# A change to a kernel

A Trainium2 kernel in raw Bass. Each change is traced through the code before it is run; then its result is given, and at the end why.

## The inputs

From the reference program:

~~~python
D_MODEL = 1024
BATCH = 1
SEQ = 1024
DEPTH = 2
DEC_BATCH = 1
DEC_SEQ = 1024
PAST_LEN = 128
N_MIXERS = 2
HEAD_DIM = 64
N_HEADS_A = 16
DILATIONS = ((128, 1), (512, 4), (2048, 16))
N_DIL = len(DILATIONS)
DIL_BLOCK_Q = 64
N_BUCKETS = 32
T5_MAX_DISTANCE = 1024
N_HEADS_B = 16
GRID_W = 64
NA_KH = 8
NA_KW = 16
NA_COL_BLOCK = 16
NA_KEY_COLS = NA_COL_BLOCK + NA_KW
N_GROUPS = 4
EXPERTS_PER_GROUP = 8
N_EXPERTS = N_GROUPS * EXPERTS_PER_GROUP
TOP_K = 2
D_EXPERT = 512
ALPHA = (2 * DEPTH) ** 0.25
BETA = (8 * DEPTH) ** -0.25
N_A_LAYERS = (DEPTH + 1) // 2
N_B_LAYERS = DEPTH // 2
LN_EPS = 1e-5
NEG_INF = -1e30
kernel_name = "hybrid_dilated_neighbourhood_hmoe_encoder"
_drawn_inputs = setup_inputs
def setup_inputs(seed: int = 0) -> dict:
    key = jax.random.key(seed)
    ks = jax.random.split(key, 17)
    f32 = jnp.float32
    def nrm(k, shape, scale):
        return jax.random.normal(k, shape, f32) * scale
    da = N_HEADS_A * HEAD_DIM
    db = N_HEADS_B * HEAD_DIM
    return {
        "x_prompt": nrm(ks[0], (BATCH, SEQ, D_MODEL), 1.0),
        "x_sample": nrm(ks[1], (DEC_BATCH, DEC_SEQ, D_MODEL), 1.0),
        "t5_table": nrm(ks[2], (N_BUCKETS, N_HEADS_A), 0.5),
        "w_qkv_a": nrm(ks[3], (N_A_LAYERS, D_MODEL, N_DIL * 3 * da), D_MODEL ** -0.5),
        "w_o_a": nrm(ks[4], (N_A_LAYERS, da, D_MODEL), BETA * da ** -0.5),
        "w_qkv_b": nrm(ks[5], (N_B_LAYERS, D_MODEL, 3 * db), D_MODEL ** -0.5),
        "w_o_b": nrm(ks[6], (N_B_LAYERS, db, D_MODEL), BETA * db ** -0.5),
        "rpb_b": nrm(ks[7], (N_B_LAYERS, N_HEADS_B, 2 * NA_KH - 1, 2 * NA_KW - 1), 0.5),
        "ln_g": 1.0 + nrm(ks[8], (DEPTH, 2, D_MODEL), 0.02),
        "ln_b": nrm(ks[9], (DEPTH, 2, D_MODEL), 0.02),
        "w_rg": nrm(ks[10], (DEPTH, D_MODEL, N_GROUPS), D_MODEL ** -0.5),
        "b_rg": nrm(ks[11], (DEPTH, N_GROUPS), 0.01),
        "w_re": nrm(ks[12], (DEPTH, D_MODEL, N_EXPERTS), D_MODEL ** -0.5),
        "b_re": nrm(ks[13], (DEPTH, N_EXPERTS), 0.01),
        "w1": nrm(ks[14], (DEPTH, N_EXPERTS, D_MODEL, D_EXPERT), D_MODEL ** -0.5),
        "w3": nrm(ks[15], (DEPTH, N_EXPERTS, D_MODEL, D_EXPERT), D_MODEL ** -0.5),
        "w2": nrm(ks[16], (DEPTH, N_EXPERTS, D_EXPERT, D_MODEL), BETA * D_EXPERT ** -0.5),
    }
def setup_inputs(seed=0):
    import zlib
    import numpy as np
    out = dict(_drawn_inputs(seed))
    spreads = {}
    factors = {'t5_table': 2.685, 'b_rg': 7.175, 'b_re': 6.652}
    for name, (base, spread) in spreads.items():
        noise = np.random.default_rng([zlib.crc32(name.encode()), seed]).standard_normal(out[name].shape)
        drawn = base * np.exp(spread * noise) if base else spread * noise
        out[name] = __import__('jax').numpy.asarray(drawn.astype(out[name].dtype))
    for name, factor in factors.items():
        out[name] = (out[name] * factor).astype(out[name].dtype)
    return out
~~~

## The kernel

This version passes the check below. Parts that the changes do not touch are left out, as marked.

~~~python
from contextlib import ExitStack, contextmanager
import math
import numpy as np
import concourse.bass as bass
from concourse import mybir
F32 = mybir.dt.float32
F32R = mybir.dt.float32r
BF16 = mybir.dt.bfloat16
I32 = mybir.dt.int32
U32 = mybir.dt.uint32
ALU = mybir.AluOpType
ACT = mybir.ActivationFunctionType
AX = mybir.AxisListType
P = 128
D = 1024
KC = D // P
# ... lines 17 to 19 left out
TILES = TOKENS // P
SEQ_TILES = SEQ // P
HALF = 512
HEADS = 16
HD = 64
PAIRS = HEADS // 2
# ... lines 26 to 35 left out
N_GROUPS = 4
# ... lines 37 to 41 left out
ALPHA = (2 * DEPTH) ** 0.25
# ... lines 43 to 84 left out
    cols = (kc[None] >= start[:, None]) & (kc[None] < start[:, None] + NA_KW)
    edge = np.where(cols, 0.0, NEG).astype(np.float32)
    t = np.arange(IN_TN) + IN_T0
    rows = (t[None] >= row[:, None] - NA_KH // 2) & (t[None] < row[:, None] + NA_KH // 2)
# ... lines 89 to 93 left out
        lo = min(max(2 * i - NA_KH // 2, 0), GRID_H - NA_KH)
        hi = min(max(2 * i + 1 - NA_KH // 2, 0), GRID_H - NA_KH) + NA_KH
# ... lines 96 to 122 left out
        self.x1 = dram("x1", (TOKENS, D))
# ... lines 124 to 129 left out
    def sem(name):
        taken.append(nc.alloc_semaphore(f"{tag}_{name}"))
        return taken[-1]
# ... lines 133 to 135 left out
def project_qkv(nc, tag, x, w, ident, classes, qT, kT, v, clear=(), bias=None):
    with ExitStack() as ctx:
        def sb(name, shape, dt=F32):
            return ctx.enter_context(nc.sbuf_tensor(f"{tag}_{name}", shape, dt))
        sem = ctx.enter_context(phase_semaphores(nc, tag))
        n_g = len(classes)
# ... lines 142 to 144 left out
        W_PARTS = 4
        WK = KC // W_PARTS
# ... lines 147 to 151 left out
        w_raw = sb("w_raw", [P, 2, KC, HALF])
# ... lines 153 to 155 left out
        ps_x = ctx.enter_context(nc.psum_tensor(f"{tag}_ps_x", [P, 2, 4, P], F32))
        ps_out = ctx.enter_context(nc.psum_tensor(f"{tag}_ps_out", [P, BANKS, HALF], F32))
        x_loaded = [sem(f"x_loaded{i}") for i in range(X_BUFS)]
        w_loaded = [sem(f"w_loaded{i}") for i in range(2)]
# ... lines 160 to 257 left out
                def load_x(i):
                    if i >= X_BUFS:
                        sp.wait_ge(x_turned, 2 * (i - X_BUFS) + 2)
                    sp.dma_start(x_rows[:, i % X_BUFS, :], x[bass.ts(i, P), :]).then_inc(x_loaded[i % X_BUFS], 16)
# ... lines 262 to 285 left out
                def turn(i):
                    pe.wait_ge(x_loaded[i % X_BUFS], 16 * (i // X_BUFS + 1))
                    for h in range(2):
                        if i >= 1:
                            pe.wait_ge(x_lo_done, 2 * (i - 1) + h + 1)
                        for k in range(4):
                            done = pe.transpose(ps_x[:, h, k, :], x_rows[:, i % X_BUFS, bass.ts(4 * h + k, P)],
                                                ident[:])
                        done.then_inc(x_turned, 1)
# ... lines 295 to 417 left out
        self.rows = ctx.enter_context(nc.sbuf_tensor("bias_rows_sb", [HEADS, N_ROW], F32))
        self.scratch, self.rpb, self.c_edge, self.c_inner = scratch, rpb, c_edge, c_inner
def bias_rows(nc, t5_table, c_bucket, rows):
    with ExitStack() as ctx:
        sem = ctx.enter_context(phase_semaphores(nc, "br"))
        table = ctx.enter_context(nc.sbuf_tensor("br_table", [N_BUCKETS + 1, HEADS], F32))
        select = ctx.enter_context(nc.sbuf_tensor("br_select", [N_BUCKETS + 1, N_ROW], F32))
        ps = ctx.enter_context(nc.psum_tensor("br_ps", [P, N_DIL, REL_ROW], F32))
# ... lines 426 to 445 left out
def dilated_attention(nc, ident, scratch):
# ... lines 447 to 462 left out
    with ExitStack() as ctx:
        def sb(name, shape, dt=F32):
            return ctx.enter_context(nc.sbuf_tensor(f"da_{name}", shape, dt))
        sem = ctx.enter_context(phase_semaphores(nc, "da"))
# ... lines 467 to 473 left out
        rows = sb("rows", [P, 2, JOBS, OROW])
        ps_s = ctx.enter_context(nc.psum_tensor("da_ps_s", [P, 4, 2, KEYS], F32))
        ps_t = ctx.enter_context(nc.psum_tensor("da_ps_t", [P, 2, 4, P], F32))
        ps_o = ctx.enter_context(nc.psum_tensor("da_ps_o", [P, 2, HALF], F32))
        padded = sem("padded")
# ... lines 479 to 482 left out
        exped = sem("exped")
# ... lines 484 to 486 left out
        stepped = sem("stepped")
# ... lines 488 to 492 left out
        with nc.Block() as block:
# ... lines 494 to 549 left out
            def _(pe):
                def scores(j):
# ... lines 552 to 557 left out
                    for head in range(2):
                        done = pe.matmul(ps_s[:, j % 4, head, 0:job["nk"]],
# ... lines 560 to 562 left out
                def transposes(j):
# ... lines 564 to 568 left out
                    for head in range(2):
                        for c in range(nc_):
                            done = pe.transpose(ps_t[:, j % 2, head * nc_ + c, :],
                                                prob[:, j % 2, head, bass.ts(c, P)], ident[:])
                    done.then_inc(turned, 1)
                def outputs(j):
# ... lines 575 to 579 left out
                    for head in range(2):
                        for c in range(nc_):
                            done = pe.matmul(ps_o[:, j % 2, bass.ts(head, V_COLS)], probT[:, j % 2, head * nc_ + c, :],
# ... lines 583 to 595 left out
            def _(dve):
                dve.memset(q_one[0:HD, :, :, 1, :], 0.0).then_inc(q_zeroed, 1)
                dve.memset(q_one[HD:P, :, :, 0, :], 0.0).then_inc(q_zeroed, 1)
                def add_bias(j):
# ... lines 600 to 606 left out
                    if j >= 3:
                        dve.wait_ge(exped, 2 * (j - 3) + 2)
                    dve.sem_inc(stepped, 1)
                    nk, col = job["nk"], job["bias"]
                    for head in range(2):
                        dve.tensor_tensor_reduce(
                            minus_s[:, j % 3, head, 0:nk], ps_s[:, j % 4, head, 0:nk],
                            bias[:, s, head, col:col + nk], -1.0, BIG, ALU.add, ALU.min,
                            rows[:, s, n, LOW + head:LOW + head + 1]).then_inc(biased, 1)
                def place(j):
# ... lines 617 to 619 left out
                    dve.tensor_copy(rows[:, u % 2, n, 0:LOW].rearrange("p (h x) -> p h x", h=2), own
# ... lines 621 to 628 left out
            def _(act):
                def store(u, g):
                    act.wait_ge(placed, u * JOBS + (g + 1) * SEQ_TILES)
                    for dst, src in out_rows(u, g):
                        act.dma_start(dst, src).then_inc(stored[u % 2], 16)
                def exps(j):
                    u, n, job = work[j]
                    for head in range(2):
# ... lines 637 to 639 left out
                        act.activation(prob[:, j % 2, head, 0:job["nk"]], minus_s[:, j % 3, head, 0:job["nk"]],
                                       ACT.Exp, bias=rows[:, u % 2, n, LOW + head:LOW + head + 1], scale=-1.0
                                       ).then_inc(exped, 1)
                def copy(j):
                    u, n, job = work[j]
                    act.wait_ge(turned, j + 1)
                    if j >= 2:
                        act.wait_ge(summed, j - 1)
                    m = 2 * job["nk"] // P
                    act.activation(probT[:, j % 2, 0:m, :], ps_t[:, j % 2, 0:m, :], ACT.Copy
                                   ).then_inc(turned_sb, 1)
                for j in range(ALL):
                    exps(j)
                    if j >= 1:
                        copy(j - 1)
                    if j >= SEQ_TILES + 5 and (j - 5) % SEQ_TILES == 0:
                        store(*divmod((j - 5) // SEQ_TILES - 1, N_DIL))
                copy(ALL - 1)
# ... lines 658 to 695 stand in the diff
        br = sb("br", [P, N_LOGITS])
        gain_sb = sb("gain", [P, D])
        shift_sb = sb("shift", [P, D])
# ... lines 699 to 711 stand in the diff
        stats = sb("stats", [P, 2, 6])
# ... lines 713 to 967 stand in the diff
            return ctx.enter_context(nc.sbuf_tensor(f"{tag}_{name}", shape, dt))
        self.logits = sb("logits", [P, TILES, N_GROUPS + N_EXPERTS])
        self.gates = sb("gates", [P, TILES, TOP_K])
        self.slots = sb("slots", [P, TILES, TOP_K], U32)
        self.table = sb("table", [1, 6, BLOCKS + 1], I32)
        (self.PACK, self.TOTAL, self.SIDE, self.FETCH, self.AHEAD, self.AFTER) = range(6)
def route_tokens(nc, tag, routing, c_iota, c_before, scratch):
    with ExitStack() as ctx:
        def sb(name, shape, dt=F32):
            return ctx.enter_context(nc.sbuf_tensor(f"{tag}_{name}", shape, dt))
        sem = ctx.enter_context(phase_semaphores(nc, tag))
        T, G, E, B = TILES, N_GROUPS, N_EXPERTS, BLOCKS + 1
        RING = 4
        iota = sb("iota", [P, B])
        before = sb("before", [P, P])
        ones = sb("ones", [P, P])
        rows = sb("rows", [P, RING, D])
        one = {n: sb(n, [P, T]) for n in ("g_max", "g_sum", "g_prob", "g_at", "max1", "at1", "max2", "at2", "gap",
                                          "gap_exp", "both", "share", "slot1", "slot2")}
        g_shift, g_exp, g_rank, g_one = (sb(n, [P, T, G]) for n in ("g_shift", "g_exp", "g_rank", "g_one"))
        masked, rank, one1, one2, both, base, picked = (sb(n, [P, T, E]) for n in (
            "masked", "rank", "one1", "one2", "chosen", "base", "picked"))
        totals, resets, running = (sb(n, [P, E, T]) for n in ("totals", "resets", "running"))
        steps = sb("steps", [P, MAX_BLOCKS_OF_ONE])
# ... lines 992 to 994 left out
        expert, change, used, new, count, side, fetch, ahead, after, none, pack = (sb(n, [1, B]) for n in (
            "expert", "change", "used", "new", "count", "side", "fetch", "ahead", "after", "none", "pack"))
        ps_before = ctx.enter_context(nc.psum_tensor(f"{tag}_ps_before", [P, T, E], F32))
        ps_total = ctx.enter_context(nc.psum_tensor(f"{tag}_ps_total", [P, T, E], F32))
        const_loaded = sem("const_loaded")
        chain = sem("chain")
        shifted = sem("shifted")
        exped = sem("exped")
# ... lines 1003 to 1007 left out
        logits, gates = routing.logits, routing.gates
# ... lines 1009 to 1014 left out
        with nc.Block() as block:
            @block.sync
            def _(sp):
                sp.dma_start(iota[:], c_iota).then_inc(const_loaded, 16)
                sp.dma_start(before[:], c_before).then_inc(const_loaded, 16)
# ... lines 1020 to 1025 left out
            def _(pool):
                pool.wait_ge(placed, 1)
                for t in range(TILES):
                    pool.wait_ge(rows_loaded[t % RING], 16 * (t // RING + 1))
                    for k in range(TOP_K):
                        pool.indirect_dma_start(
                            out=scratch.xs, out_offset=bass.IndirectOffsetOnAxis(
                                ap=routing.slots[:, t, k:k + 1], axis=0),
                            in_=rows[:, t % RING, :], in_offset=None).then_inc(scattered[t % RING], 16)
                for i in range(RING):
                    pool.wait_ge(scattered[i], 16 * TOP_K * (TILES // RING))
            @block.tensor
            def _(pe):
                pe.wait_ge(const_loaded, 32)
# ... lines 1040 to 1082 left out
                dve.tensor_tensor(o["gap"], o["max2"], o["max1"], ALU.subtract).then_inc(shifted, 1)
# ... lines 1084 to 1134 left out
def experts(nc, tag, routing, w1, w3, w2, ident, scratch):
    with ExitStack() as ctx:
        def sb(name, shape, dt=F32):
            return ctx.enter_context(nc.sbuf_tensor(f"{tag}_{name}", shape, dt))
        def ps(name, shape):
            return ctx.enter_context(nc.psum_tensor(f"{tag}_{name}", shape, F32))
        sem = ctx.enter_context(phase_semaphores(nc, tag))
        FC = D_EXPERT // P
# ... lines 1143 to 1156 left out
        ps_x = ps("ps_x", [P, 2, 4, P])
        ps_gate = ps("ps_gate", [P, D_EXPERT])
        ps_up = ps("ps_up", [P, D_EXPERT])
        ps_h = ps("ps_h", [P, FC, P])
# ... lines 1161 to 1163 left out
        x_loaded = sem("x_loaded")
# ... lines 1165 to 1191 left out
        def over_blocks(eng, body, start=1):
# ... lines 1193 to 1201 left out
                def load_x(b):
                    sp.wait_ge(x_turned, 2 * b + 2)
                    sp.dma_start(x_row[:], scratch.xs[bass.ds(b * P, P), :]).then_inc(x_loaded, 16)
# ... lines 1205 to 1248 left out
                def turn_x(b):
                    pe.wait_ge(x_loaded, 16 * b + 16)
                    for h in range(2):
                        if not first(b):
                            pe.wait_ge(x_lo, 2 * b + h - 1)
                        for k in range(4):
                            done = pe.transpose(ps_x[:, h, k, :], x_row[:, bass.ts(4 * h + k, P)], ident[:])
                        done.then_inc(x_turned, 1)
# ... lines 1257 to 1436 left out
        def sb(name, shape, dt=F32):
            return ctx.enter_context(nc.sbuf_tensor(f"{tag}_{name}", shape, dt))
        sem = ctx.enter_context(phase_semaphores(nc, tag))
        gain_sb = sb("gain", [P, D])
        shift_sb = sb("shift", [P, D])
        x1 = sb("x1", [P, RING, D])
# ... lines 1443 to 1445 left out
        stats = sb("stats", [P, 2, 6])
        mean_var = sb("mean_var", [P, 2, 2])
        power = sb("power", [P, 1])
        guess = sb("guess", [P, 2, 1])
        check, fix, rstd = (sb(n, [P, 1]) for n in ("check", "fix", "rstd"))
        centred = sb("centred", [P, D])
        x2 = sb("x2", [P, 2, D])
        ps_r = ctx.enter_context(nc.psum_tensor(f"{tag}_ps_r", [P, SETS, 2, HALF], F32))
        const_loaded = sem("const_loaded")
        x1_loaded = [sem(f"x1_loaded{i}") for i in range(RING)]
        gathered = [sem(f"gathered{i}") for i in range(RING)]
        ready = sem("ready")
        alphas_done = sem("alphas_done")
        weighted = sem("weighted")
        summed = sem("summed")
        halves = sem("halves")
        aggregated = sem("aggregated")
        var_done = sem("var_done")
        guessed = sem("guessed")
        checked = sem("checked")
        fixed = sem("fixed")
        rooted = sem("rooted")
        gained = sem("gained")
        done_rows = sem("done_rows")
        stepped = sem("stepped")
# ... lines 1471 to 1538 left out
                def measure(t):
                    u = t % 2
                    for h in range(2):
                        dve.wait_ge(summed, 2 * t + h + 1)
                        dve.bn_stats(stats[:, h, :], ps_r[:, t % SETS, h, :]).then_inc(halves, 1)
                    dve.wait_ge(halves, 2 * t + 2)
                    dve.sem_inc(stepped, 1)
                    dve.bn_aggr(mean_var[:, u, :], stats[:]).then_inc(aggregated, 1)
                    dve.wait_ge(aggregated, t + 1)
                    dve.tensor_scalar(mean_var[:, u, 1:2], mean_var[:, u, 1:2], LN_EPS, None, ALU.add
                                      ).then_inc(var_done, 1)
# ... lines 1550 to 1582 left out
        for head in range(2):
# ... lines 1584 to 1586 left out
        def sb(name, shape, dt=F32):
            return ctx.enter_context(nc.sbuf_tensor(f"ga_{name}", shape, dt))
        sem = ctx.enter_context(phase_semaphores(nc, "ga"))
# ... lines 1590 to 1596 left out
        rows = sb("rows", [P, 2, SEQ_TILES, OROW])
        ps_s = ctx.enter_context(nc.psum_tensor("ga_ps_s", [P, 2, 2, HALF], F32))
        ps_t = ctx.enter_context(nc.psum_tensor("ga_ps_t", [P, 2, 4, P], F32))
        ps_o = ctx.enter_context(nc.psum_tensor("ga_ps_o", [P, 2, HALF], F32))
# ... lines 1601 to 1604 left out
        stepped = sem("stepped")
        exped = sem("exped")
# ... lines 1607 to 1716 left out
                def store(u):
                    hp, s = units[u]
                    act.wait_ge(placed, (u + 1) * JOBS)
                    act.dma_start(scratch.o[0, bass.ts(s, SEQ), bass.ts(hp, OROW)].rearrange(
                        "(t p) n -> p t n", p=P), rows[:, s]).then_inc(stored[s], 16)
# ... lines 1722 to 1754 left out
    scratch = Scratch(nc)
    with nc.sbuf_tensor("ident", [P, P], F32) as ident:
# ... lines 1757 to 1792 left out
~~~

## The check

Each version is built for the chip and then run in the instruction-level simulator with its race detector on. The run must end, and the outputs must be finite and agree with the reference within bounds. A version can fail by a data race, a semaphore race, a deadlock, NaN or inf, wrong values, a read of memory that it has not written, or a refusal by the build. The simulator fills memory that was never written with NaN and refuses most reads of bytes that still belong to an earlier tile.

## Change 1, to the kernel above

~~~diff
--- before.py
+++ after.py
@@ -658,38 +658,23 @@
                 store(len(units) - 1, N_DIL - 1)
                 for i in range(2):
                     act.wait_ge(stored[i], 16 * N_STORE * PAIRS)
-def staged(eng, count, steps):
-    most = max(lag for lag, _ in steps)
-    first = most + (count - most) % 2
-    def turn(n):
-        for lag, fn in steps:
-            if 0 <= n - lag < count:
-                fn(n - lag, (n - lag) % 2)
-    for n in range(first):
-        turn(n)
-    with eng.Fori(0, (count - first) // 2) as i:
-        for w in range(2):
-            for lag, fn in steps:
-                fn(2 * i + (first + w - lag), (first + w - lag) % 2)
-    for n in range(count, count + most):
-        turn(n)
-def rounds(t, u):
-    return t // 2 + 1 if isinstance(t, int) else (t - u) // 2 + 1
 def first(t):
     return isinstance(t, int) and t == 0
 def row_broadcast(row):
     return bass.AP(row.tensor, row.offset, [[0, P], [1, row.shape[-1]]])
 def merge_and_norm(nc, tag, n_g, x, w_o, gain, shift, w_rg, b_rg, w_re, b_re, ident, logits, scratch):
     N_LOGITS = N_GROUPS + N_EXPERTS
-    MIX = 5 if n_g > 1 else 1
-    NORM = 8
+    W_PARTS = 4
+    WK = KC // W_PARTS
+    H_BANKS = 3
+    AHEAD = 3
     with ExitStack() as ctx:
         def sb(name, shape, dt=F32):
             return ctx.enter_context(nc.sbuf_tensor(f"{tag}_{name}", shape, dt))
         def ps(name, shape):
             return ctx.enter_context(nc.psum_tensor(f"{tag}_{name}", shape, F32))
         sem = ctx.enter_context(phase_semaphores(nc, tag))
-        w_raw = sb("w_raw", [P, 2, D])
+        w_raw = sb("w_raw", [P, KC, D])
         wo_hi = sb("wo_hi", [P, KC, D], F32R)
         wo_lo = sb("wo_lo", [P, KC, D], F32R)
         wr = sb("wr", [P, KC, P])
@@ -699,13 +684,10 @@
         o_in = sb("o_in", [P, 2, n_g, PAIRS * OROW])
         x_in = sb("x_in", [P, 2, D])
         low = sb("low", [P, HEADS])
-        gap = sb("gap", [P, n_g, HEADS])
-        part = sb("part", [P, n_g, HEADS])
-        mass = sb("mass", [P, n_g, HEADS])
+        gap, part, mass, weight = (sb(n, [P, n_g, HEADS]) for n in ("gap", "part", "mass", "weight"))
         total = sb("total", [P, HEADS])
         inverse = sb("inverse", [P, HEADS])
-        weight = sb("weight", [P, n_g, HEADS])
-        merged = sb("merged", [P, D])
+        merged = sb("merged", [P, 2, D])
         oT_hi = sb("oT_hi", [P, 2, KC, P], F32R)
         oT_lo = sb("oT_lo", [P, 2, KC, P], F32R)
         res = sb("res", [P, D])
@@ -713,255 +695,318 @@
         mean_var = sb("mean_var", [P, 2, 2])
         power = sb("power", [P, 1])
         guess = sb("guess", [P, 2, 1])
-        check = sb("check", [P, 1])
-        fix = sb("fix", [P, 1])
-        rstd = sb("rstd", [P, 1])
+        check, fix, rstd = (sb(n, [P, 1]) for n in ("check", "fix", "rstd"))
+        centred = sb("centred", [P, D])
         x1 = sb("x1", [P, 2, D])
         x1T = sb("x1T", [P, KC, P])
         ps_o = ps("ps_o", [P, 2, 4, P])
         ps_x = ps("ps_x", [P, 2, 4, P])
-        ps_h = ps("ps_h", [P, 2, HALF])
+        ps_h = ps("ps_h", [P, H_BANKS, HALF])
         ps_l = ps("ps_l", [P, P])
-        w_loaded = [sem(f"w_loaded{i}") for i in range(2)]
-        const_loaded = sem("const_loaded")
+        w_loaded = [sem(f"w_loaded{i}") for i in range(W_PARTS)]
+        norm_loaded, route_loaded = sem("norm_loaded"), sem("route_loaded")
         o_loaded = [sem(f"o_loaded{i}") for i in range(2)]
         x_loaded = [sem(f"x_loaded{i}") for i in range(2)]
-        padded = sem("padded")
-        wo_hi_done = sem("wo_hi_done")
-        wo_lo_done = sem("wo_lo_done")
-        mix = sem("mix")
-        small = sem("small")
-        stepped = sem("stepped")
-        outer = sem("outer")
-        exped = sem("exped")
-        middle = sem("middle")
-        merges = sem("merges")
-        o_turned = sem("o_turned")
-        o_hi = sem("o_hi")
-        o_lo = sem("o_lo")
-        projected = sem("projected")
-        added = sem("added")
-        normed = sem("normed")
-        guessed = sem("guessed")
-        x1_done = sem("x1_done")
-        scaled = sem("scaled")
-        x1_turned = sem("x1_turned")
-        x1T_done = sem("x1T_done")
-        routed = sem("routed")
-        logits_done = sem("logits_done")
         x1_stored = [sem(f"x1_stored{i}") for i in range(2)]
+        (padded, ready, wo_hi_done, wo_lo_done, lowest, gapped, exped, massed, totalled, inverted, weighted, scaled,
+         middle, outer, merges, o_turned, o_hi, o_lo, projected, added, halves, stepped, aggregated, var_done, guessed,
+         checked, gained, fixed, rooted, x1_done, x1_turned, x1T_done, routed, logits_done) = (sem(n) for n in (
+             "padded", "ready", "wo_hi_done", "wo_lo_done", "lowest", "gapped", "exped", "massed", "totalled",
+             "inverted", "weighted", "scaled", "middle", "outer", "merges", "o_turned", "o_hi", "o_lo", "projected",
+             "added", "halves", "stepped", "aggregated", "var_done", "guessed", "checked", "gained", "fixed", "rooted",
+             "x1_done", "x1_turned", "x1T_done", "routed", "logits_done"))
         def heads(slot, g):
             return o_in[:, slot, g].rearrange("p (a h d) -> p a h d", a=PAIRS, h=2)[:, :, :, 0:HD]
         def stat(slot, which):
             at = (LOW, HD)[which]
             return o_in[:, slot].rearrange("p g (a n) -> p g a n", n=OROW)[:, :, :, at:at + 2]
+        def by_pair(w):
+            return w.rearrange("p (a h) -> p a h", h=2)
+        def by_branch(w):
+            return w.rearrange("p g (a h) -> p g a h", h=2)
         def spread(w):
-            return w.rearrange("p (a h) -> p a h", h=2).unsqueeze(3).to_broadcast([P, PAIRS, 2, HD])
+            return by_pair(w).unsqueeze(3).to_broadcast([P, PAIRS, 2, HD])
         with nc.Block() as block:
             @block.sync
             def _(sp):
-                sp.dma_start(gain_sb[:], row_broadcast(gain)).then_inc(const_loaded, 16)
-                sp.dma_start(shift_sb[:], row_broadcast(shift)).then_inc(const_loaded, 16)
-                sp.dma_start(br[:, 0:N_GROUPS], row_broadcast(b_rg)).then_inc(const_loaded, 16)
-                sp.dma_start(br[:, N_GROUPS:], row_broadcast(b_re)).then_inc(const_loaded, 16)
-                sp.wait_ge(padded, 1)
-                sp.dma_start(wr[:, :, 0:N_GROUPS], w_rg.rearrange("(k p) n -> p k n", p=P)).then_inc(const_loaded, 16)
-                sp.dma_start(wr[:, :, N_GROUPS:N_LOGITS], w_re.rearrange("(k p) n -> p k n", p=P)
-                             ).then_inc(const_loaded, 16)
-                for k in range(KC):
-                    if k >= 2:
-                        sp.wait_ge(wo_lo_done, k - 1)
-                    sp.dma_start(w_raw[:, k % 2, :], w_o[bass.ts(k, P), :]).then_inc(w_loaded[k % 2], 16)
-                def load(t, u):
-                    sp.wait_ge(merges, t + 1)
-                    sp.dma_start(o_in[:, u], scratch.o[0:n_g, bass.ts(t, P), :].rearrange("g p n -> p g n")
-                                 ).then_inc(o_loaded[u], 16)
-                    sp.wait_ge(added, 2 * t + 2)
-                    sp.dma_start(x_in[:, u], x[bass.ts(t, P), :]).then_inc(x_loaded[u], 16)
-                staged(sp, TILES, [(0, load)])
+                def load_o(t):
+                    if t >= 2:
+                        sp.wait_ge(merges, t - 1)
+                    sp.dma_start(o_in[:, t % 2], scratch.o[0:n_g, bass.ts(t, P), :].rearrange("g p n -> p g n")
+                                 ).then_inc(o_loaded[t % 2], 16)
+                def load_x(t):
+                    if t >= 2:
+                        sp.wait_ge(added, 2 * (t - 2) + 2)
+                    sp.dma_start(x_in[:, t % 2], x[bass.ts(t, P), :]).then_inc(x_loaded[t % 2], 16)
+                load_o(0)
+                for i in range(W_PARTS):
+                    sp.dma_start(w_raw[:, WK * i:WK * i + WK, :],
+                                 w_o[WK * i * P:WK * (i + 1) * P, :].rearrange("(k p) n -> p k n", p=P)
+                                 ).then_inc(w_loaded[i], 16)
+                load_o(1)
+                load_x(0)
+                load_x(1)
+                for t in range(2, TILES):
+                    load_o(t)
+                    load_x(t)
             @block.tensor
             def _(pe):
-                pe.sem_inc(projected, 4)
-                pe.sem_inc(x1_turned, 4)
-                pe.sem_inc(routed, 1)
-                pe.wait_ge(const_loaded, 96)
-                def turn_x(t, u):
+                def turn_o(t):
+                    pe.wait_ge(merges, t + 1)
+                    for h in range(2):
+                        if t:
+                            pe.wait_ge(o_lo, 2 * (t - 1) + h + 1)
+                        for k in range(4):
+                            done = pe.transpose(ps_o[:, h, k, :], merged[:, t % 2, bass.ts(4 * h + k, P)], ident[:])
+                        done.then_inc(o_turned, 1)
+                def project(t, h):
+                    pe.wait_ge(o_lo, 2 * t + 2)
+                    bank, cols = (2 * t + h) % H_BANKS, bass.ts(h, HALF)
+                    if 2 * t + h >= H_BANKS:
+                        pe.wait_ge(added, 2 * t + h - H_BANKS + 1)
+                    for k in range(KC):
+                        if t == 0:
+                            pe.wait_ge(wo_lo_done, k // WK + 1)
+                        parts = ((oT_hi[:, t % 2, k], wo_hi[:, k, cols]), (oT_hi[:, t % 2, k], wo_lo[:, k, cols]),
+                                 (oT_lo[:, t % 2, k], wo_hi[:, k, cols]))
+                        for m, (stationary, moving) in enumerate(parts):
+                            done = pe.matmul(ps_h[:, bank, :], stationary, moving, start=(k == 0 and m == 0),
+                                             stop=(k == KC - 1 and m == 2))
+                    done.then_inc(projected, 1)
+                def turn_x(t):
                     pe.wait_ge(x1_done, t + 1)
                     for h in range(2):
-                        pe.wait_ge(x1T_done, 2 * t + h + 1)
+                        if t:
+                            pe.wait_ge(x1T_done, 2 * (t - 1) + h + 1)
                         for k in range(4):
-                            done = pe.transpose(ps_x[:, h, k, :], x1[:, u, bass.ts(4 * h + k, P)], ident[:])
+                            done = pe.transpose(ps_x[:, h, k, :], x1[:, t % 2, bass.ts(4 * h + k, P)], ident[:])
                         done.then_inc(x1_turned, 1)
-                def turn_o(t, u):
-                    pe.wait_ge(merges, t + 3)
-                    for h in range(2):
-                        pe.wait_ge(o_lo, 2 * t + h + 1)
-                        for k in range(4):
-                            done = pe.transpose(ps_o[:, h, k, :], merged[:, bass.ts(4 * h + k, P)], ident[:])
-                        done.then_inc(o_turned, 1)
-                def project(t, u):
-                    pe.wait_ge(o_lo, 2 * t + 4)
-                    pe.wait_ge(wo_lo_done, KC)
-                    for h in range(2):
-                        pe.wait_ge(added, 2 * t + h + 3)
-                        for k in range(KC):
-                            cols = bass.ts(h, HALF)
-                            parts = ((oT_hi[:, u, k], wo_hi[:, k, cols]), (oT_hi[:, u, k], wo_lo[:, k, cols]),
-                                     (oT_lo[:, u, k], wo_hi[:, k, cols]))
-                            for m, (stationary, moving) in enumerate(parts):
-                                done = pe.matmul(ps_h[:, h, :], stationary, moving, start=(k == 0 and m == 0),
-                                                 stop=(k == KC - 1 and m == 2))
-                        done.then_inc(projected, 1)
-                def route(t, u):
-                    pe.wait_ge(x1T_done, 2 * t + 4)
-                    pe.wait_ge(logits_done, t + 1)
+                def route(t):
+                    pe.wait_ge(x1T_done, 2 * t + 2)
+                    if t == 0:
+                        pe.wait_ge(route_loaded, 64)
+                    else:
+                        pe.wait_ge(logits_done, t)
                     for k in range(KC):
                         done = pe.matmul(ps_l[:], x1T[:, k, :], wr[:, k, :], start=(k == 0), stop=(k == KC - 1))
                     done.then_inc(routed, 1)
-                staged(pe, TILES, [(2, turn_x), (0, turn_o), (0, project), (2, route)])
+                turn_o(0)
+                for t in range(TILES):
+                    project(t, 0)
+                    if t + 1 < TILES:
+                        turn_o(t + 1)
+                    if t >= 2:
+                        turn_x(t - 2)
+                    project(t, 1)
+                    if t >= 2:
+                        route(t - 2)
+                for t in range(TILES - 2, TILES):
+                    turn_x(t)
+                    route(t)
             @block.scalar
             def _(act):
-                act.sem_inc(x1T_done, 2)
-                for i in range(2):
-                    act.sem_inc(x1_stored[i], 16)
-                for k in range(KC):
-                    act.wait_ge(w_loaded[k % 2], 16 * (k // 2 + 1))
-                    act.activation(wo_hi[:, k, :], w_raw[:, k % 2, :], ACT.Copy).then_inc(wo_hi_done, 1)
-                def exp(t, u):
+                def exp(t):
                     if n_g > 1:
-                        act.wait_ge(mix, MIX * t + 2)
+                        act.wait_ge(gapped, t + 1)
                         act.activation(part[:], gap[:], ACT.Exp).then_inc(exped, 1)
-                def store(t, u):
-                    act.wait_ge(x1_done, t + 1)
-                    act.dma_start(scratch.x1[bass.ts(t, P), :], x1[:, u, :]).then_inc(x1_stored[u], 16)
-                def copy_x(t, u):
-                    for h in range(2):
-                        act.wait_ge(x1_turned, 2 * t + h + 5)
-                        act.wait_ge(routed, t + 1)
-                        act.activation(x1T[:, 4 * h:4 * h + 4, :], ps_x[:, h], ACT.Copy).then_inc(x1T_done, 1)
-                def hi(t, u):
+                def scale(t):
+                    if n_g > 1:
+                        act.wait_ge(weighted, t + 1)
+                        for g in (0, 2):
+                            for head in range(HEADS):
+                                rows = heads(t % 2, g)[:, head // 2, head % 2, :]
+                                done = act.activation(rows, rows, ACT.Copy, scale=weight[:, g, head:head + 1])
+                        done.then_inc(scaled, 1)
+                def hi(t):
                     for h in range(2):
                         act.wait_ge(o_turned, 2 * t + h + 1)
-                        act.wait_ge(projected, 2 * t + 2)
-                        act.activation(oT_hi[:, u, 4 * h:4 * h + 4, :], ps_o[:, h], ACT.Copy).then_inc(o_hi, 1)
-                staged(act, TILES, [(0, exp), (2, store), (2, copy_x), (0, hi)])
+                        if t >= 2:
+                            act.wait_ge(projected, 2 * (t - 2) + 2)
+                        act.activation(oT_hi[:, t % 2, 4 * h:4 * h + 4, :], ps_o[:, h], ACT.Copy).then_inc(o_hi, 1)
+                def copy_x(t):
+                    for h in range(2):
+                        act.wait_ge(x1_turned, 2 * t + h + 1)
+                        if t:
+                            act.wait_ge(routed, t)
+                        act.activation(x1T[:, 4 * h:4 * h + 4, :], ps_x[:, h], ACT.Copy).then_inc(x1T_done, 1)
+                def store(t):
+                    act.wait_ge(x1_done, t + 1)
+                    act.dma_start(scratch.x1[bass.ts(t, P), :], x1[:, t % 2, :]).then_inc(x1_stored[t % 2], 16)
+                act.dma_start(gain_sb[:], row_broadcast(gain)).then_inc(norm_loaded, 16)
+                act.dma_start(shift_sb[:], row_broadcast(shift)).then_inc(norm_loaded, 16)
+                act.dma_start(br[:, 0:N_GROUPS], row_broadcast(b_rg)).then_inc(route_loaded, 16)
+                act.dma_start(br[:, N_GROUPS:], row_broadcast(b_re)).then_inc(route_loaded, 16)
+                act.wait_ge(padded, 1)
+                act.dma_start(wr[:, :, 0:N_GROUPS], w_rg.rearrange("(k p) n -> p k n", p=P)).then_inc(route_loaded, 16)
+                act.dma_start(wr[:, :, N_GROUPS:N_LOGITS], w_re.rearrange("(k p) n -> p k n", p=P)
+                              ).then_inc(route_loaded, 16)
+                exp(0)
+                scale(0)
+                for i in range(W_PARTS):
+                    ks = slice(WK * i, WK * i + WK)
+                    act.wait_ge(w_loaded[i], 16)
+                    act.activation(wo_hi[:, ks, :], w_raw[:, ks, :], ACT.Copy).then_inc(wo_hi_done, 1)
+                hi(0)
+                for t in range(1, AHEAD):
+                    exp(t)
+                    scale(t)
+                for t in range(TILES):
+                    if t >= 1:
+                        store(t - 1)
+                    if t + AHEAD < TILES:
+                        exp(t + AHEAD)
+                        scale(t + AHEAD)
+                    if t + 1 < TILES:
+                        hi(t + 1)
+                    if t >= 2:
+                        copy_x(t - 2)
+                store(TILES - 1)
+                for t in range(TILES - 2, TILES):
+                    copy_x(t)
                 for i in range(2):
-                    act.wait_ge(x1_stored[i], 16 * (TILES // 2 + 1))
+                    act.wait_ge(x1_stored[i], 16 * (TILES // 2))
             @block.gpsimd
             def _(pool):
-                pool.memset(power[:], -0.5).then_inc(scaled, 1)
-                pool.wait_ge(scaled, 1)
-                pool.wait_ge(const_loaded, 96)
-                def weigh_middle(t, u):
-                    if n_g > 1:
-                        pool.wait_ge(mix, MIX * t + 5)
-                        pool.tensor_tensor(heads(u, 1), heads(u, 1), spread(weight[:, 1, :]), ALU.mult
-                                           ).then_inc(middle, 1)
-                def guess_root(t, u):
-                    pool.wait_ge(normed, NORM * t + 4)
-                    pool.tensor_tensor(guess[:, u], mean_var[:, u, 1:2], power[:], ALU.pow).then_inc(guessed, 1)
-                def affine(t, u):
-                    pool.wait_ge(normed, NORM * t + 8)
-                    pool.tensor_tensor(x1[:, u], x1[:, u], gain_sb[:], ALU.mult).then_inc(scaled, 1)
-                    pool.wait_ge(scaled, t + 2)
-                    pool.tensor_tensor(x1[:, u], x1[:, u], shift_sb[:], ALU.add).then_inc(x1_done, 1)
-                staged(pool, TILES, [(0, weigh_middle), (1, guess_root), (1, affine)])
+                pool.memset(power[:], -0.5).then_inc(ready, 1)
+                pool.wait_ge(ready, 1)
+                for t in range(TILES):
+                    pool.wait_ge(var_done, t + 1)
+                    pool.tensor_tensor(guess[:, t % 2], mean_var[:, t % 2, 1:2], power[:], ALU.pow).then_inc(guessed, 1)
             @block.vector
             def _(dve):
-                dve.sem_inc(merges, 2)
-                dve.sem_inc(o_lo, 2)
-                dve.sem_inc(added, 4)
-                dve.sem_inc(logits_done, 1)
-                dve.memset(wr[:], 0.0).then_inc(padded, 1)
-                dve.wait_ge(const_loaded, 96)
-                for k in range(KC):
-                    dve.wait_ge(wo_hi_done, k + 1)
-                    dve.tensor_tensor(wo_lo[:, k, :], w_raw[:, k % 2, :], wo_hi[:, k, :].bitcast(F32), ALU.subtract
-                                      ).then_inc(wo_lo_done, 1)
-                def mix_branches(t, u):
-                    dve.wait_ge(o_loaded[u], 16 * rounds(t, u))
-                    dense = merged[:].rearrange("p (a h d) -> p a h d", a=PAIRS, h=2)
+                def dense(t):
+                    return merged[:, t % 2].rearrange("p (a h d) -> p a h d", a=PAIRS, h=2)
+                def merged_free(t):
+                    if t >= 2:
+                        dve.wait_ge(o_turned, 2 * (t - 2) + 2)
+                def weigh_first(t):
+                    u = t % 2
+                    dve.wait_ge(o_loaded[u], 16 * (t // 2 + 1))
                     if n_g == 1:
-                        dve.reciprocal(weight[:, 0, :].rearrange("p (a h) -> p a h", h=2), stat(u, 1)[:, 0]
-                                       ).then_inc(mix, 1)
-                        dve.wait_ge(mix, t + 1)
-                        if not first(t):
-                            dve.wait_ge(o_turned, 2 * t)
-                        dve.tensor_tensor(dense, heads(u, 0), spread(weight[:, 0, :]), ALU.mult).then_inc(merges, 1)
+                        dve.reciprocal(by_pair(weight[:, 0, :]), stat(u, 1)[:, 0]).then_inc(weighted, 1)
+                        dve.wait_ge(weighted, t + 1)
+                        merged_free(t)
+                        dve.tensor_tensor(dense(t), heads(u, 0), spread(weight[:, 0, :]), ALU.mult).then_inc(merges, 1)
                         return
-                    base = MIX * t
-                    dve.tensor_reduce(low[:].rearrange("p (a h) -> p a h", h=2),
-                                      stat(u, 0).rearrange("p g a h -> p a h g"), AX.X, ALU.min).then_inc(mix, 1)
-                    dve.wait_ge(mix, base + 1)
-                    dve.tensor_tensor(gap[:].rearrange("p g (a h) -> p g a h", h=2),
-                                      low[:].rearrange("p (a h) -> p a h", h=2).unsqueeze(1).to_broadcast(
-                                          [P, n_g, PAIRS, 2]), stat(u, 0), ALU.subtract).then_inc(mix, 1)
+                    dve.tensor_reduce(by_pair(low[:]), stat(u, 0).rearrange("p g a h -> p a h g"), AX.X, ALU.min
+                                      ).then_inc(lowest, 1)
+                    dve.wait_ge(lowest, t + 1)
+                    dve.tensor_tensor(by_branch(gap[:]), by_pair(low[:]).unsqueeze(1).to_broadcast([P, n_g, PAIRS, 2]),
+                                      stat(u, 0), ALU.subtract).then_inc(gapped, 1)
+                def weigh_rest(t):
+                    if n_g == 1:
+                        return
+                    u = t % 2
                     dve.wait_ge(exped, t + 1)
-                    dve.tensor_tensor(mass[:].rearrange("p g (a h) -> p g a h", h=2),
-                                      part[:].rearrange("p g (a h) -> p g a h", h=2), stat(u, 1), ALU.mult
-                                      ).then_inc(mix, 1)
-                    dve.wait_ge(mix, base + 3)
-                    dve.tensor_reduce(total[:], mass[:].rearrange("p g h -> p h g"), AX.X, ALU.add).then_inc(mix, 1)
-                    dve.wait_ge(mix, base + 4)
-                    dve.reciprocal(inverse[:], total[:]).then_inc(small, 1)
-                    dve.wait_ge(small, 3 * t + 1)
+                    dve.tensor_tensor(by_branch(mass[:]), by_branch(part[:]), stat(u, 1), ALU.mult).then_inc(massed, 1)
+                    dve.wait_ge(massed, t + 1)
+                    dve.tensor_reduce(total[:], mass[:].rearrange("p g h -> p h g"), AX.X, ALU.add
+                                      ).then_inc(totalled, 1)
+                    dve.wait_ge(totalled, t + 1)
+                    dve.reciprocal(inverse[:], total[:]).then_inc(inverted, 1)
+                    dve.wait_ge(inverted, t + 1)
                     dve.tensor_tensor(weight[:], part[:], inverse[:].unsqueeze(1).to_broadcast([P, n_g, HEADS]),
-                                      ALU.mult).then_inc(mix, 1)
-                    dve.wait_ge(mix, base + 5)
-                    dve.tensor_tensor(heads(u, 0), heads(u, 0), spread(weight[:, 0, :]), ALU.mult)\
-                       .then_inc(small, 1)
-                    dve.tensor_tensor(heads(u, 2), heads(u, 2), spread(weight[:, 2, :]), ALU.mult)\
-                       .then_inc(small, 1)
-                    dve.wait_ge(small, 3 * t + 3)
-                    if not first(t):
-                        dve.wait_ge(o_turned, 2 * t)
-                    dve.tensor_tensor(dense, heads(u, 0), heads(u, 2), ALU.add).then_inc(outer, 1)
+                                      ALU.mult).then_inc(weighted, 1)
+                    dve.wait_ge(weighted, t + 1)
+                    dve.tensor_tensor(heads(u, 1), heads(u, 1), spread(weight[:, 1, :]), ALU.mult).then_inc(middle, 1)
+                def blend(t):
+                    if n_g == 1:
+                        return
+                    u = t % 2
+                    dve.wait_ge(scaled, t + 1)
+                    merged_free(t)
+                    dve.wait_ge(middle, t + 1)
+                    dve.tensor_tensor(dense(t), heads(u, 0), heads(u, 1), ALU.add).then_inc(outer, 1)
                     dve.wait_ge(outer, t + 1)
-                    dve.wait_ge(middle, t + 1)
-                    dve.tensor_tensor(dense, dense, heads(u, 1), ALU.add).then_inc(merges, 1)
-                def add_residual(t, u):
-                    dve.wait_ge(x_loaded[u], 16 * rounds(t, u))
-                    if not first(t):
-                        dve.wait_ge(normed, NORM * t)
-                    for h in range(2):
-                        dve.wait_ge(projected, 2 * t + h + 5)
-                        dve.scalar_tensor_tensor(out=res[:, bass.ts(h, HALF)], in0=x_in[:, u, bass.ts(h, HALF)],
-                                                 scalar=ALPHA, in1=ps_h[:, h, :], op0=ALU.mult, op1=ALU.add
-                                                 ).then_inc(added, 1)
-                def lo(t, u):
+                    dve.tensor_tensor(dense(t), dense(t), heads(u, 2), ALU.add).then_inc(merges, 1)
+                def lo(t):
                     for h in range(2):
                         dve.wait_ge(o_hi, 2 * t + h + 1)
-                        at = (slice(None), u, slice(4 * h, 4 * h + 4))
+                        at = (slice(None), t % 2, slice(4 * h, 4 * h + 4))
                         dve.tensor_tensor(oT_lo[at], ps_o[:, h], oT_hi[at].bitcast(F32), ALU.subtract
                                           ).then_inc(o_lo, 1)
-                def norm(t, u):
-                    base = NORM * t
+                def add_residual(t):
+                    dve.wait_ge(x_loaded[t % 2], 16 * (t // 2 + 1))
+                    if t:
+                        dve.wait_ge(gained, t)
                     for h in range(2):
-                        dve.wait_ge(added, 2 * t + h + 5)
-                        dve.bn_stats(stats[:, h, :], res[:, bass.ts(h, HALF)]).then_inc(normed, 1)
-                    dve.wait_ge(normed, base + 2)
+                        dve.wait_ge(projected, 2 * t + h + 1)
+                        dve.scalar_tensor_tensor(out=res[:, bass.ts(h, HALF)], in0=x_in[:, t % 2, bass.ts(h, HALF)],
+                                                 scalar=ALPHA, in1=ps_h[:, (2 * t + h) % H_BANKS, :], op0=ALU.mult,
+                                                 op1=ALU.add).then_inc(added, 1)
+                def measure(t):
+                    u = t % 2
+                    for h in range(2):
+                        dve.wait_ge(added, 2 * t + h + 1)
+                        dve.bn_stats(stats[:, h, :], res[:, bass.ts(h, HALF)]).then_inc(halves, 1)
+                    dve.wait_ge(halves, 2 * t + 2)
                     dve.sem_inc(stepped, 1)
-                    dve.bn_aggr(mean_var[:, u, :], stats[:]).then_inc(normed, 1)
-                    dve.wait_ge(normed, base + 3)
+                    dve.bn_aggr(mean_var[:, u, :], stats[:]).then_inc(aggregated, 1)
+                    dve.wait_ge(aggregated, t + 1)
                     dve.tensor_scalar(mean_var[:, u, 1:2], mean_var[:, u, 1:2], LN_EPS, None, ALU.add
-                                      ).then_inc(normed, 1)
+                                      ).then_inc(var_done, 1)
+                def centre(t):
+                    u = t % 2
                     dve.wait_ge(guessed, t + 1)
                     dve.scalar_tensor_tensor(out=check[:], in0=mean_var[:, u, 1:2], scalar=guess[:, u],
-                                             in1=guess[:, u], op0=ALU.mult, op1=ALU.mult).then_inc(normed, 1)
-                    dve.wait_ge(normed, base + 5)
-                    dve.tensor_scalar(fix[:], check[:], -0.5, 1.5, ALU.mult, ALU.add).then_inc(normed, 1)
-                    dve.wait_ge(normed, base + 6)
-                    dve.tensor_tensor(rstd[:], guess[:, u], fix[:], ALU.mult).then_inc(normed, 1)
-                    dve.wait_ge(normed, base + 7)
-                    dve.wait_ge(x1_stored[u], 16 * rounds(t, u))
-                    dve.wait_ge(x1_turned, 2 * t + 2)
-                    dve.tensor_scalar(x1[:, u], res[:], mean_var[:, u, 0:1], rstd[:], ALU.subtract, ALU.mult
-                                      ).then_inc(normed, 1)
-                def keep_logits(t, u):
-                    dve.wait_ge(routed, t + 2)
-                    at = logits[:, t] if isinstance(t, int) else logits[:, bass.ds(t, 1)].rearrange("p a n -> p (a n)")
-                    dve.tensor_tensor(at, ps_l[:, 0:N_LOGITS], br[:], ALU.add).then_inc(logits_done, 1)
-                staged(dve, TILES, [(0, mix_branches), (1, add_residual), (0, lo), (1, norm), (3, keep_logits)])
+                                             in1=guess[:, u], op0=ALU.mult, op1=ALU.mult).then_inc(checked, 1)
+                    if t:
+                        dve.wait_ge(x1_done, t)
+                    else:
+                        dve.wait_ge(norm_loaded, 32)
+                    dve.scalar_tensor_tensor(out=centred[:], in0=res[:], scalar=mean_var[:, u, 0:1], in1=gain_sb[:],
+                                             op0=ALU.subtract, op1=ALU.mult).then_inc(gained, 1)
+                def finish(t):
+                    u = t % 2
+                    dve.wait_ge(checked, t + 1)
+                    dve.tensor_scalar(fix[:], check[:], -0.5, 1.5, ALU.mult, ALU.add).then_inc(fixed, 1)
+                    dve.wait_ge(fixed, t + 1)
+                    dve.tensor_tensor(rstd[:], guess[:, u], fix[:], ALU.mult).then_inc(rooted, 1)
+                    dve.wait_ge(rooted, t + 1)
+                    dve.wait_ge(gained, t + 1)
+                    if t >= 2:
+                        dve.wait_ge(x1_stored[u], 16 * (t // 2))
+                        dve.wait_ge(x1_turned, 2 * (t - 2) + 2)
+                    dve.scalar_tensor_tensor(out=x1[:, u], in0=centred[:], scalar=rstd[:], in1=shift_sb[:],
+                                             op0=ALU.mult, op1=ALU.add).then_inc(x1_done, 1)
+                def keep_logits(t):
+                    dve.wait_ge(routed, t + 1)
+                    dve.tensor_tensor(logits[:, t], ps_l[:, 0:N_LOGITS], br[:], ALU.add).then_inc(logits_done, 1)
+                dve.memset(wr[:], 0.0).then_inc(padded, 1)
+                weigh_first(0)
+                weigh_rest(0)
+                blend(0)
+                for i in range(W_PARTS):
+                    ks = slice(WK * i, WK * i + WK)
+                    dve.wait_ge(wo_hi_done, i + 1)
+                    dve.tensor_tensor(wo_lo[:, ks, :], w_raw[:, ks, :], wo_hi[:, ks, :].bitcast(F32), ALU.subtract
+                                      ).then_inc(wo_lo_done, 1)
+                lo(0)
+                dve.wait_ge(route_loaded, 64)
+                for t in range(1, AHEAD):
+                    weigh_first(t)
+                    weigh_rest(t)
+                    blend(t)
+                for t in range(TILES + 1):
+                    if t >= 1:
+                        add_residual(t - 1)
+                        measure(t - 1)
+                    if t + AHEAD < TILES:
+                        weigh_first(t + AHEAD)
+                    if t >= 1:
+                        centre(t - 1)
+                    if t + AHEAD < TILES:
+                        weigh_rest(t + AHEAD)
+                    if t >= 1:
+                        finish(t - 1)
+                    if t + 1 < TILES:
+                        lo(t + 1)
+                    if t + AHEAD < TILES:
+                        blend(t + AHEAD)
+                    if t >= 3:
+                        keep_logits(t - 3)
+                for t in range(TILES - 2, TILES):
+                    keep_logits(t)
 class Routing:
     def __init__(self, ctx, nc, tag):
         def sb(name, shape, dt=F32):
~~~

### Trace

1. Hunks in the diff's order.
   - `staged` and `rounds` are removed and `first` stays. New constants are `W_PARTS = 4`, `WK = 2`, `H_BANKS = 3` and `AHEAD = 3`.
   - `w_raw` grows to `[P, KC, D]`, `merged` gets two slots, `centred` is new, and `ps_h` goes from 2 to 3 banks.
   - Counters such as `mix`, `small` and `normed` are split into one semaphore per event, and the credits given by `sem_inc` at the start are gone.
   - Sync queue: `load_o` and `load_x`, then a loop over t that issues both.
   - Tensor queue: `turn_o`, `project(t, h)`, `turn_x`, `route`, now unrolled.
   - Scalar queue: constant loads, `exp`, a new `scale` of branches 0 and 2, `hi`, `copy_x`, `store`.
   - Pool queue: only the `pow` guess. Vector queue: the mix of tile t+3 interleaved with the norm of tile t-1.

2. PSUM. `ps_o` is 2*4*128*4 = 4096 B (2 banks), `ps_x` 2 banks, `ps_h` 3 banks and `ps_l` 512 B. That is 7 banks plus part of the eighth, inside the eight banks of 2 KiB that the Trainium skill's PSUM page gives.

3. SBUF. `w_raw` adds 24 KiB, `merged` 4 and `centred` 4. The three weight arrays hold 96 KiB. The total needs `OROW` and the outer tensors, whose lines are left out, so it cannot be formed exactly. With `OROW` near 132 the phase holds about 186 KiB against roughly 208 usable. No overflow is shown.

4. Semaphores. The unpacking has 34 targets and 34 names in matching order. Twelve more come from the lists and the two load counters, giving 46, far below 256.

5. Do the weights cross correctly? Part i loads rows `WK*i*P` to `WK*(i+1)*P` into `w_raw` slices 2i and 2i+1 with its own semaphore. Scalar waits 16, copies and increments `wo_hi_done`. Vector waits i+1. PE waits `k // WK + 1` for tile 0, so k=7 waits 4. Each slice has its own storage, so nothing is overwritten. This closes.

6. Is the in-place `scale` legal and ordered? It reads `weight[:, g, head:head + 1]` after `weighted >= t+1`, and its rows are the same for input and output. Vector's `blend(t)` waits `scaled >= t+1`, incremented by the last of 32 activations on a queue the skill calls strict FIFO. `weight` is rewritten only by `weigh_rest(t+1)`, after `blend(t)`. This also closes.

7. `ps_h` rotation. Flat index n = 2t+h uses bank n % 3 and waits `added >= n-2`. For n=3 (tile 1, h=1) the bank is 0 and the wait is 1, which is the reader of n=0. For n=31 the bank is 1 and the wait is 29, the reader of n=28. Sound, provided the readers ever run.

8. Now the Sync queue against Vector. Before its loop Sync issues `load_o(0)`, the weights, `load_o(1)`, `load_x(0)` and `load_x(1)`. In the loop, t=2 issues `load_o(2)` after `merges >= 1`, then `load_x(2)`, which runs `sp.wait_ge(added, 2 * (t - 2) + 2)`, that is `added >= 2`. Only after that wait does t=3 reach `load_o(3)`.

9. What does Vector need before it can raise `added` to 2? Its prologue mixes tiles 0, 1 and 2. Tile 2 waits `o_loaded[0] >= 32`, met by `load_o(2)`. `blend(2)` waits `o_turned >= 2`, met by `turn_o(0)`. Then the main loop starts at t=0. `if t >= 1` skips `add_residual`, and `if t + AHEAD < TILES` calls `weigh_first(3)`.
   - `weigh_first(3)` has u = 1 and runs `dve.wait_ge(o_loaded[u], 16 * (t // 2 + 1))`, which is `o_loaded[1] >= 32`.
   - `load_o(1)` supplied 16. The other 16 can come only from `load_o(3)`.

10. Could any other instruction break this? `added` is incremented only in `add_residual`. `add_residual(0)` is first called in Vector's iteration t=1, behind `weigh_first(3)`. The old opening `dve.sem_inc(added, 4)` is removed, and no credit replaces it. So Sync holds `load_o(3)` behind `added >= 2`, while Vector holds `add_residual(0)` behind `load_o(3)`. The cycle is closed on every schedule. It also stands for `n_g == 1`, because the `o_loaded` wait precedes that branch. `TILES` is left out as a number, but the two 1024-token inputs make it at least 8, so `3 < TILES` holds.

11. Is there a second cycle, on the Scalar queue, for `n_g` of 3? In iteration t=1 Scalar first runs `store(0)`, waiting `x1_done >= 1`, and only then `exp(4)`. Vector's iteration 1 runs `weigh_rest(4)`, waiting `exped >= 5`, before `finish(0)`, the only source of the first `x1_done`. After `exp(0)` to `exp(3)` `exped` is 4. This is another certain cycle, one iteration later.

12. Does any fault come ahead of the stop? `gap`, `part`, `low`, `mass` and `inverse` are each rewritten after a wait that covers their last reader. `o_in[:, 0]` is refilled for tile 2 after `merges >= 1`, which follows `blend(0)`. `wr` is zeroed before its loads through `padded`. No race or unwritten read is seen in tiles 0 to 2.

13. Weighing. The first fault met is the wait of `weigh_first(3)` on `o_loaded[1] >= 32`, with `load_o(3)` stuck behind `load_x(2)`. It needs no particular timing. The `exped`/`x1_done` cycle would follow if the first were absent. The forecast is a deadlock in the first call of `merge_and_norm`.

Verdict before the run: it deadlocks (chance of passing: 2 in 100).

### Result

The version deadlocked.

~~~text
DeadlockException: Deadlock detected!
simulate(): machine quiescent with 73 timeline(s) still parked — deadlock:
  core 0 I-21332: parked on SemWait { wait: SyncWait { sync_type: semaphore, id: 132, ant_name: Some("a_mn_added"), wait_mode: sem_ge_imm, wait_value: Some(2), wait_reg: None }, receive_overhead_ns: 0 }
  core 0 I-21474: parked on SemWait { wait: SyncWait { sync_type: semaphore, id: 130, ant_name: Some("a_mn_o_lo"), wait_mode: sem_ge_imm, wait_value: Some(4), wait_reg: None }, receive_overhead_ns: 29 }
~~~

## Trying a fix

Steps 8 to 10 found it: `a_mn_added` parked at 2 is `load_x(2)` on Sync, ahead of `load_o(3)`. `o_lo` at 4 is PE waiting for `lo(1)`. Sync must issue `load_o(3)` first, and Scalar must run `store` after `scale`, for step 11.

~~~diff
--- before.py
+++ after.py
@@ -747,6 +747,8 @@
                 load_x(0)
                 load_x(1)
+                load_o(2)
                 for t in range(2, TILES):
-                    load_o(t)
+                    if t + 1 < TILES:
+                        load_o(t + 1)
                     load_x(t)
             @block.tensor
@@ -852,9 +854,9 @@
                     scale(t)
                 for t in range(TILES):
-                    if t >= 1:
-                        store(t - 1)
                     if t + AHEAD < TILES:
                         exp(t + AHEAD)
                         scale(t + AHEAD)
+                    if t >= 1:
+                        store(t - 1)
                     if t + 1 < TILES:
                         hi(t + 1)
@@ -884,4 +886,6 @@
                     dve.wait_ge(o_loaded[u], 16 * (t // 2 + 1))
                     if n_g == 1:
+                        if t:
+                            dve.wait_ge(merges, t)
                         dve.reciprocal(by_pair(weight[:, 0, :]), stat(u, 1)[:, 0]).then_inc(weighted, 1)
                         dve.wait_ge(weighted, t + 1)
~~~

`load_o(t + 1)` now precedes `load_x(t)`, whose reader runs before `weigh_first(t + 2)`. `store(t - 1)` still precedes `hi(t + 1)`, and `finish(t - 1)` precedes `lo(t + 1)`, so both cycles open. For `n_g == 1` the added `merges` wait keeps the next reciprocal from rewriting `weight` under an unfinished multiply. No space is added. The remaining risk is a race that the deadlock hid, perhaps around the in-place scaling, which signals once for 32 activations. Chance of passing: 80 in 100.

The patched version passed the check.

The run confirms that both cycles are gone and that nothing left in the patched version fails the check; a chip was not tried. Moving `load_o` and `store` cures them. `load_x(t)` now stands behind `load_o(t + 1)`, which waits for `merges >= t`. Vector reaches that count before it runs `add_residual(t - 2)`, for which `load_x(t)` waits anyway, so `load_x(t)` gains no later event to wait for. The `merges` wait was not tested alone, so its need is unproven. In the forecast, "whose reader" is wrong: `add_residual(t)` runs after `weigh_first(t + 2)`; `add_residual(t - 2)`, for which `load_x(t)` waits, runs before it.

## Why change 1 failed

The rule comes from the code: an in-order queue must not put a load behind a wait that only later work of that load's own consumer can meet. Before the change, Vector mixed only one tile ahead of `add_residual`, so the loads never needed work that stood behind them. The credit of 4 on `added` made no difference to this: the old wait for `2 * t + 2` with the credit and the new wait for `2 * (t - 2) + 2` without it both ask for `add_residual(t - 2)`. The same waits would hang a chip, though that was not run.

The trace in hindsight. The forecast was right, and steps 8 to 10 decided it. The credit that step 10 mentions is not part of the cause, because the new waits are lower by the same 4 and are skipped for the first two tiles. The failing run settles the first cycle.

The second cycle in step 11 holds in the code, but no run showed it by itself. The patched version does not have it, because `store(t - 1)` now follows `exp(t + AHEAD)` and `scale(t + AHEAD)`.

Step 6, "rewritten only by `weigh_rest(t+1)`", holds for `n_g > 1`, the case in which `scale` runs, but not in general: with `n_g == 1` the reciprocal in `weigh_first` writes `weight`.

Step 12, "No race", left that case out. `weigh_first(2)` rewrites `weight` with no wait on `merges` reaching 2, while tile 1's multiply may still read it. The patched version has that wait. Whether the detector objects without it was not run.

Step 3 guessed `OROW`. Step 7's n=31 assumed 16 tiles, a count left out.

To carry over. When a change deepens lookahead on a consuming engine, walk each in-order load queue and check that the load for the farthest tile is not behind a wait that only later work of that consumer can meet. Check the other engines' queues in the same way for stores placed ahead of lookahead work.
